# A change to a kernel

A Trainium2 kernel in Tile. Each change is traced through the code before it is run; then its result is given, and at the end why.

## The inputs

From the reference program:

~~~python
D_MODEL = 1024
BATCH = 1
SEQ = 512
DEPTH = 1
N_HEADS_A = 8
HEAD_DIM_A = 64
N_IDX_HEADS = 16
IDX_DIM = 64
TOPK_MAX = 256
N_HEADS_B = 8
QK_NOPE_DIM = 64
QK_ROPE_DIM = 32
V_DIM_B = 64
Q_LORA = 384
KV_LORA = 256
D_MIX = N_HEADS_A * HEAD_DIM_A + N_HEADS_B * V_DIM_B
D_FF = 2816
ROPE_THETA = 10000.0
EPS = 1e-6
Q_BLOCK = 128
PROJ_SIZES = (
    N_HEADS_A * HEAD_DIM_A,
    HEAD_DIM_A,
    HEAD_DIM_A,
    N_IDX_HEADS * IDX_DIM,
    IDX_DIM,
    N_IDX_HEADS,
    Q_LORA,
    KV_LORA,
    QK_ROPE_DIM,
)
D_PROJ = sum(PROJ_SIZES)
kernel_name = "hybrid_dsa_mla_macaron"
_drawn_inputs = setup_inputs
def setup_inputs(seed: int = 0) -> dict:
    key = jax.random.key(seed)
    ks = jax.random.split(key, 20)
    def w(k, shape, fan_in):
        return jax.random.normal(k, shape, jnp.float32) * (fan_in ** -0.5)
    def gain(k, shape):
        return 1.0 + 0.1 * jax.random.normal(k, shape, jnp.float32)
    L = DEPTH
    return {
        "x": jax.random.normal(ks[0], (BATCH, SEQ, D_MODEL), jnp.float32),
        "g_ffn1": gain(ks[1], (L, D_MODEL)),
        "w1_gate": w(ks[2], (L, D_MODEL, D_FF), D_MODEL),
        "w1_up": w(ks[3], (L, D_MODEL, D_FF), D_MODEL),
        "w1_down": w(ks[4], (L, D_FF, D_MODEL), D_FF),
        "g_mix": gain(ks[5], (L, D_MODEL)),
        "w_in": w(ks[6], (L, D_MODEL, D_PROJ), D_MODEL),
        "g_q_lat": gain(ks[7], (L, Q_LORA)),
        "g_kv_lat": gain(ks[8], (L, KV_LORA)),
        "w_uq": w(ks[9], (L, Q_LORA, N_HEADS_B * (QK_NOPE_DIM + QK_ROPE_DIM)), Q_LORA),
        "w_ukv": w(ks[10], (L, KV_LORA, N_HEADS_B * (QK_NOPE_DIM + V_DIM_B)), KV_LORA),
        "w_out": w(ks[11], (L, D_MIX, D_MODEL), D_MIX),
        "g_ffn2": gain(ks[12], (L, D_MODEL)),
        "w2_gate": w(ks[13], (L, D_MODEL, D_FF), D_MODEL),
        "w2_up": w(ks[14], (L, D_MODEL, D_FF), D_MODEL),
        "w2_down": w(ks[15], (L, D_FF, D_MODEL), D_FF),
        "g_final": gain(ks[16], (D_MODEL,)),
    }
def setup_inputs(seed=0):
    import zlib
    import numpy as np
    out = dict(_drawn_inputs(seed))
    spreads = {}
    factors = {'g_q_lat': 5.571, 'g_kv_lat': 3.918, 'g_ffn2': 3.705}
    for name, (base, spread) in spreads.items():
        noise = np.random.default_rng([zlib.crc32(name.encode()), seed]).standard_normal(out[name].shape)
        drawn = base * np.exp(spread * noise) if base else spread * noise
        out[name] = __import__('jax').numpy.asarray(drawn.astype(out[name].dtype))
    for name, factor in factors.items():
        out[name] = (out[name] * factor).astype(out[name].dtype)
    return out
~~~

## The kernel

This version passes the check below. Parts that the changes do not touch are left out, as marked.

~~~python
from contextlib import ExitStack
import concourse.bass as bass
import concourse.tile as tile
from concourse import mybir
from concourse.masks import make_identity
from concourse._compat import with_exitstack
F32 = mybir.dt.float32
F32R = mybir.dt.float32r
AF = mybir.ActivationFunctionType
ALU = mybir.AluOpType
P = 128
T = 512
D = 1024
ND = D // P
FF = 2816
NF = FF // P
NT = T // P
EPS = 1e-6
NEG = -1.0e30
TAKEN = -3.0e38
TOPK = 128
QA0, KA0, VA0, QI0, KI0, WI0, CQ0, CKV0, KR0 = 0, 512, 576, 640, 1664, 1728, 1744, 2128, 2384
class Kernel:
    def __init__(self, ctx, tc):
        self.tc = tc
        self.nc = tc.nc
        pool = lambda name, **k: ctx.enter_context(tc.tile_pool(name=name, bufs=1, **k))
        self.const = pool("const")
        self.resp = pool("resp")
        self.xp = pool("xp")
        self.rawp = pool("rawp")
        self.whp = pool("whp")
        self.psp = pool("psp", space=bass.MemoryType.PSUM)
        self.n = 0
        self.stream = []
        self.loaded = 0
        self.prepared = 0
    def name(self, s):
        self.n += 1
        return f"{s}_{self.n}"
    def ps(self, tag, bufs):
        return self.psp.tile([P, 512], F32, tag=tag, name=self.name(tag), bufs=bufs)
    def acc(self):
        return self.ps("acc", 4)
    def sc(self):
        return self.ps("sc", 2)
    def tr(self):
        return self.ps("tr", 2)
    def xh(self):
        return self.xp.tile([P, T], F32R, tag="xh", name=self.name("xh"), bufs=8)
    def xl(self):
        return self.xp.tile([P, T], F32R, tag="xl", name=self.name("xl"), bufs=8)
    def raw(self):
        return self.rawp.tile([P, 2048], F32, tag="raw", name=self.name("raw"), bufs=2)
    def split(self, hi, lo, src, lo_engine=None):
        self.nc.scalar.activation(hi, src, AF.Copy)
        (lo_engine or self.nc.vector).tensor_tensor(out=lo, in0=src, in1=hi.bitcast(F32), op=ALU.subtract)
    def whl(self):
        t = lambda k: self.whp.tile([P, 1024], F32R, tag="w", name=self.name(k), bufs=6)
        return t("wh"), t("wl")
    def add_weights(self, load, prep):
        self.stream.append([load, prep, None])
        return len(self.stream) - 1
    def weights(self, k, ahead=2, loads_ahead=6):
        n = len(self.stream)
        while self.loaded < min(n, k + loads_ahead + 1):
            if self.stream[self.loaded][0]:
                self.stream[self.loaded][0]()
            self.loaded += 1
        while self.prepared < min(n, k + ahead + 1):
            s = self.stream[self.prepared]
            s[2] = s[1]()
            self.prepared += 1
        return self.stream[k][2]
    def mm3(self, out, wh, wl, xh, xl, first, last):
        mm = self.nc.tensor.matmul
        mm(out, wh, xh, start=first, stop=False)
        mm(out, wh, xl, start=False, stop=False)
        mm(out, wl, xh, start=False, stop=last)
class Norm:
    def __init__(self, k, dim, n, work):
        self.k, self.dim, self.n, self.work = k, dim, n, work
        self.sum, self.i = None, 0
    def add(self, t):
        k, nc = self.k, self.k.nc
        sq = self.work()
        nc.scalar.activation(sq, t, AF.Square)
        self.i += 1
        if self.sum is None:
            self.sum = sq
        elif self.i < self.n:
            nc.gpsimd.tensor_tensor(out=self.sum, in0=self.sum, in1=sq, op=ALU.add)
        else:
            self.last = sq
    def finish(self):
        k, nc = self.k, self.k.nc
        ps = k.tr()
        for t in range(NT):
            for j, s in enumerate((self.sum, self.last)):
                nc.tensor.matmul(ps[:, t:t + 1], s[:, t * P:(t + 1) * P], k.ones, start=(j == 0), stop=(j == 1))
        return rstd_of(k, ps[:, :NT], self.dim)
def rstd_of(k, ms, dim):
    nc = k.nc
    m = k.const.tile([P, NT], F32, tag="ms", name=k.name("ms"), bufs=2)
    nc.scalar.activation(m, ms, AF.Identity, bias=k.eps, scale=1.0 / dim)
    col = k.const.tile([P, NT], F32, tag="rcol", name=k.name("rcol"), bufs=3)
    nc.gpsimd.tensor_tensor(out=col, in0=m, in1=k.mhalf, op=ALU.pow)
    return col
def rows_of(k, col, out):
    nc = k.nc
    pb = k.tr()
    for t in range(NT):
        nc.tensor.matmul(pb[:, t * P:(t + 1) * P], col[:, t:t + 1].to_broadcast([P, P]), k.ident, start=True, stop=True)
    nc.scalar.activation(out, pb, AF.Copy)
    return out
def scaled_split(k, src, g):
    nc = k.nc
    h, l = k.xh(), k.xl()
    nc.scalar.activation(h, src, AF.Copy, scale=g)
    nc.vector.scalar_tensor_tensor(out=l, in0=src, scalar=g, in1=h.bitcast(F32), op0=ALU.mult, op1=ALU.subtract)
    return h, l
def add_ffn_up(k, wg, wu):
    ids = []
# ... lines 124 to 126 left out
        def load(w, key, c=c, cell=cell):
            def f():
                r = k.raw().rearrange("p (d f) -> p d f", d=ND)
                nc.sync.dma_start(r, w[:, c * 256:(c + 1) * 256].rearrange("(d p) f -> p d f", p=P))
                cell[key] = r
            return f
        def prep(key, j, cell=cell):
            def f():
                h, l = k.whl()
                h, l = (x.rearrange("p (d f) -> p d f", d=ND) for x in (h, l))
                k.split(h, l, cell[key][:, :, j * P:(j + 1) * P])
                return h, l
            return f
# ... lines 140 to 143 left out
def ffn_up(k, ids, xs, rows, hT, work):
    nc = k.nc
    out = []
    for ig, iu in ids:
        ps = []
# ... lines 149 to 154 left out
        g = work.tile([P, T], F32, tag="fg", name=k.name("fg"), bufs=2)
        u = work.tile([P, T], F32, tag="fu", name=k.name("fu"), bufs=2)
# ... lines 157 to 164 left out
FGROUPS = [(0, 8), (8, 16), (16, 22)]
def add_down_T(k, w):
    ids = []
# ... lines 168 to 171 left out
            def load(dp=dp, f0=f0, f1=f1, cell=cell):
                r = k.raw()[:, :(f1 - f0) * 256].rearrange("p (f d) -> p f d", f=f1 - f0)
                nc.sync.dma_start(r, w[f0 * P:f1 * P, dp * 256:(dp + 1) * 256].rearrange("(f p) d -> p f d", p=P))
                cell["r"] = r
            def prep(j, f0=f0, f1=f1, cell=cell):
                def f():
                    h, l = k.whl()
                    h, l = (x[:, :(f1 - f0) * P].rearrange("p (f d) -> p f d", f=f1 - f0) for x in (h, l))
                    k.split(h, l, cell["r"][:, :, j * P:(j + 1) * P])
                    return h, l
                return f
            ids.append([k.add_weights(load if j == 0 else None, prep(j)) for j in range(2)])
    return ids
def down_T(k, ids, hs, done):
    it = iter(ids)
    for dp in range(ND // 2):
        ps = [k.acc(), k.acc()]
        for f0, f1 in FGROUPS:
            for j, i in enumerate(next(it)):
                wh, wl = k.weights(i)
                for f in range(f0, f1):
                    k.mm3(ps[j], wh[:, f - f0, :], wl[:, f - f0, :], hs[f][0], hs[f][1], f == 0, f == NF - 1)
        for j in range(2):
            done(2 * dp + j, ps[j])
def add_down(k, w):
    ids = []
    nc = k.nc
    for half in range(2):
        for c0 in range(0, NF, 4):
            c1 = min(NF, c0 + 4)
            cell = {}
            def load(half=half, c0=c0, c1=c1, cell=cell):
                r = k.raw()[:, :(c1 - c0) * 512].rearrange("p (f d) -> p f d", f=c1 - c0)
                nc.sync.dma_start(r, w[c0 * P:c1 * P, half * 512:(half + 1) * 512].rearrange("(f p) d -> p f d", p=P))
                cell["r"] = r
            def prep(f, c0=c0, cell=cell):
                def g():
                    h, l = k.whl()
                    h, l = (x.rearrange("p (f d) -> p f d", f=2) for x in (h, l))
                    k.split(h, l, cell["r"][:, f - c0:f - c0 + 2, :])
                    return h, l
                return g
# ... lines 214 to 218 left out
        ps = [k.acc() for _ in range(NT)]
        mine = [(f, i) for h, f, i in ids if h == half]
# ... lines 221 to 233 left out
def add_mixer_weights(k, w_in, w_uq, w_ukv, w_out):
    nc = k.nc
    ids = {}
    def rows(ap):
        return ap.rearrange("(d p) f -> p d f", p=P)
    def w3(x, a):
        return x.rearrange("p (a b) -> p a b", a=a)
    lo = nc.gpsimd
    cell = {}
    def load_t():
        r = k.raw()[:, :ND * 240].rearrange("p (d f) -> p d f", d=ND)
        nc.sync.dma_start(r[:, :, 0:128], rows(w_in[:, KA0:KA0 + 128]))
        nc.sync.dma_start(r[:, :, 128:208], rows(w_in[:, KI0:KI0 + 80]))
        nc.sync.dma_start(r[:, :, 208:240], rows(w_in[:, KR0:KR0 + 32]))
        cell["t"] = r
    def prep_t(half):
        def f():
            h, l = (w3(x, ND) for x in k.whl())
            o = 32 * half
            for a, b, n in ((0, o, 32), (32, 128 + o, 32), (64, 208 + 16 * half, 16), (80, 192, 16), (96, 64 + o, 32)):
                k.split(h[:, :, a:a + n], l[:, :, a:a + n], cell["t"][:, :, b:b + n])
            return h, l
        return f
    ids["t"] = [k.add_weights(load_t, prep_t(0)), k.add_weights(None, prep_t(1))]
    def rope_chunk(col):
        c = {}
        def load():
            r = k.raw()
            nc.sync.dma_start(w3(r, ND), rows(w_in[:, col:col + 256]))
            c["r"] = r
        def prep(half):
            def f():
                h, l = k.whl()
                src = c["r"].rearrange("p (a b) -> p a b", b=64)[:, :, 32 * half:32 * half + 32]
                k.split(w3(h, 32), w3(l, 32), src, lo)
                return w3(h, ND), w3(l, ND)
            return f
        return [k.add_weights(load, prep(0)), k.add_weights(None, prep(1))]
    ids["qi"] = [rope_chunk(QI0 + 256 * i) for i in range(4)]
    ids["qa"] = [rope_chunk(QA0 + 256 * i) for i in range(2)]
    def plain(col, n):
        c = {}
        def load():
            r = k.raw()[:, :ND * n * P].rearrange("p (d f) -> p d f", d=ND)
            nc.sync.dma_start(r, rows(w_in[:, col:col + n * P]))
            c["r"] = r
        def prep(j):
            def f():
                h, l = (w3(x, ND) for x in k.whl())
                k.split(h, l, c["r"][:, :, j * P:(j + 1) * P], lo)
                return h, l
            return f
        return [k.add_weights(load if j == 0 else None, prep(j)) for j in range(n)]
    ids["lat"] = plain(CQ0, 2) + plain(CQ0 + 256, 2) + plain(CQ0 + 512, 1)
    kv = {}
    def load_kv():
        r = k.raw()
        nc.sync.dma_start(w3(r, 2), rows(w_ukv))
        kv["r"] = r
    def prep_kv(o):
        def f():
            h, l = k.whl()
            src = kv["r"].rearrange("p (a b) -> p a b", b=P)[:, :, o:o + 64]
            k.split(w3(h, 16), w3(l, 16), src, lo)
            return w3(h, 2), w3(l, 2)
        return f
    ids["kv"] = [k.add_weights(load_kv, prep_kv(0)), k.add_weights(None, prep_kv(64))]
    uq = {}
    def load_uq(c):
        def f():
            r = k.raw()[:, :3 * 384]
            nc.sync.dma_start(w3(r, 3), rows(w_uq[:, c * 384:(c + 1) * 384]))
            uq[c] = r.rearrange("p (a h b) -> p a h b", a=3, h=4)
        return f
    def prep_pe():
        h, l = k.whl()
        for half in range(2):
            for c in range(2):
                hv, lv = (x[:, :768].rearrange("p (a s h b) -> p a s h b", a=3, s=2, h=8)[:, :, half, 4 * c:4 * c + 4, :]
                          for x in (h, l))
                k.split(hv, lv, uq[c][:, :, :, 64 + 16 * half:80 + 16 * half], lo)
        return tuple(x[:, :768].rearrange("p (a s b) -> p a s b", a=3, s=2) for x in (h, l))
    def prep_nope(c):
        def f():
            h, l = k.whl()
            hv, lv = (x[:, :768].rearrange("p (a h b) -> p a h b", a=3, h=4) for x in (h, l))
            k.split(hv, lv, uq[c][:, :, :, 0:64], lo)
            return tuple(x[:, :768].rearrange("p (a s b) -> p a s b", a=3, s=2) for x in (h, l))
        return f
    def load_uq_both():
        load_uq(0)()
        load_uq(1)()
# ... lines 326 to 331 left out
def plain_rows(k, w, dp):
    nc = k.nc
    c = {}
    def load():
        r = k.raw().rearrange("p (d f) -> p d f", d=ND)
        nc.sync.dma_start(r, w[:, dp * 256:(dp + 1) * 256].rearrange("(d p) f -> p d f", p=P))
        c["r"] = r
    def prep(j):
        def f():
            h, l = (x.rearrange("p (d f) -> p d f", d=ND) for x in k.whl())
            k.split(h, l, c["r"][:, :, j * P:(j + 1) * P], nc.gpsimd)
            return h, l
        return f
    return [k.add_weights(load if j == 0 else None, prep(j)) for j in range(2)]
def mixer(k, mp, ids, xs, rows1, tabs, g_q, g_kv, row_tile, out_done):
    nc = k.nc
    f32 = lambda: mp.tile([P, T], F32, tag="f", name=k.name("f"), bufs=7)
    f32r = lambda: mp.tile([P, T], F32R, tag="h", name=k.name("h"), bufs=6)
    small = lambda n: mp.tile([P, n], F32, tag=f"s{n}", name=k.name("s"), bufs=6)
    move = nc.sync.dma_start
    def table(src, rows):
        c, s = (mp.tile([P, T], F32, tag="tab", name=k.name("tab"), bufs=2) for _ in range(2))
        nc.sync.dma_start(c, src[0])
        nc.sync.dma_start(s, src[1])
        for t in (c, s):
            nc.gpsimd.tensor_tensor(out=t, in0=t, in1=rows, op=ALU.mult)
        return c, s
    def proj(i, n0=0):
        wh, wl = k.weights(i)
        p = k.acc()[:, n0:]
        for d in range(ND):
            k.mm3(p, wh[:, d, :], wl[:, d, :], xs[d][0][:, n0:], xs[d][1][:, n0:], d == 0, d == ND - 1)
        return p
    def rope(pa, pb, tab, n0=0):
        c, s = (t[:, n0:] for t in tab)
        a1, a2, b1, b2 = (f32()[:, n0:] for _ in range(4))
        nc.vector.tensor_tensor(out=a1, in0=pa, in1=c, op=ALU.mult)
        nc.vector.tensor_tensor(out=b1, in0=pa, in1=s, op=ALU.mult)
        nc.vector.tensor_tensor(out=a2, in0=pb, in1=s, op=ALU.mult)
        nc.vector.tensor_tensor(out=b2, in0=pb, in1=c, op=ALU.mult)
        nc.gpsimd.tensor_tensor(out=a1, in0=a1, in1=a2, op=ALU.subtract)
        nc.gpsimd.tensor_tensor(out=b1, in0=b1, in1=b2, op=ALU.add)
        return a1, b1
    def hl(src, n0=0, eng=None):
        h, l = f32r()[:, n0:], f32r()[:, n0:]
        k.split(h, l, src, eng)
        return h, l
    def mv(dst, src):
        move(dst.bitcast(F32), src.bitcast(F32))
    tk = table(tabs[1], rows1)
    a, b = rope(proj(ids["t"][0]), proj(ids["t"][1]), tk)
    (ah, al), (bh, bl) = hl(a), hl(b)
    kst = lambda nm: mp.tile([P, T], F32R, tag="kst", name=k.name(nm), bufs=4)
    kah, kal, kih, kil = (kst(x) for x in ("kah", "kal", "kih", "kil"))
    for o, hi, lo in ((32, kih, kil), (0, kah, kal)):
        for dst, sa, sb in ((hi, ah, bh), (lo, al, bl)):
            for q in range(4):
                mv(dst[32 * q:32 * q + 32, :], (sa if q % 2 == 0 else sb)[o:o + 32, :])
    kpe = mp.tile([64, T], F32R, tag="kpe", name="kpe", bufs=1)
    for q, s in enumerate((ah, bh, al, bl)):
        mv(kpe[16 * q:16 * q + 16, :], s[64:80, :])
    va = mp.tile([P, NT, P], F32R, tag="va", name="va", bufs=1)
    wt = mp.tile([P, NT, 16], F32, tag="wt", name="wt", bufs=1)
    for half, src in enumerate((a, b)):
# ... lines 396 to 404 left out
    score = {i: mp.tile([P, T], F32, tag="idx", name=f"idx_{i}", bufs=3)[:, :(i + 1) * P] for i in range(1, NT)}
    cm = lambda i: k.cmask[:, 384 - P * i:]
    ta = table(tabs[0], rows1)
    def q_stacks(ab, make, n0=0):
        (ah, al), (bh, bl) = ab
        out = []
        for h in range(4):
            s = make()
            for q, src in enumerate((ah, bh, al, bl)):
                mv(s[32 * q:32 * q + 32, n0:], src[32 * h:32 * h + 32, :])
            out.append(s)
        return out
    def index_heads(c, stacks):
        for j, s in enumerate(stacks):
            h = 4 * c + j
            for i in range(1, NT):
                n = (i + 1) * P
                p = k.sc()[:, :n]
                q = s[:, i * P:(i + 1) * P]
                nc.tensor.matmul(p, q, kih[:, :n], start=True, stop=False)
                nc.tensor.matmul(p, q, kil[:, :n], start=False, stop=True)
                r = f32()[:, :n]
                nc.scalar.activation(r, p, AF.Relu)
                nc.vector.scalar_tensor_tensor(out=score[i], in0=r, scalar=wt[:, i, h:h + 1],
                                               in1=cm(i) if h == 0 else score[i], op0=ALU.mult, op1=ALU.add)
    qst = lambda: mp.tile([P, T], F32R, tag="qst", name=k.name("qst"), bufs=6)
    pending = None
    for c in range(4):
        pa, pb = (proj(i, P) for i in ids["qi"][c])
        a, b = rope(pa, pb, ta, P)
        st = q_stacks((hl(a, P, nc.gpsimd), hl(b, P, nc.gpsimd)), qst, P)
        if pending:
            index_heads(*pending)
        pending = (c, st)
    def topk():
        for i in range(1, NT):
            s = score[i]
            for _ in range(TOPK // 8):
                m8 = small(8)
                nc.vector.max(out=m8, in_=s)
                nc.vector.match_replace(out=s, in_to_replace=m8, in_values=s, imm_value=TAKEN)
                yield
            nc.vector.tensor_scalar(out=s, in0=s, scalar1=TAKEN, scalar2=NEG, op0=ALU.not_equal, op1=ALU.mult)
            yield
    rounds = topk()
    def background(n):
        for _ in range(n):
            next(rounds, None)
    qa = []
    mkqa = lambda: mp.tile([P, T], F32R, tag="qa", name=k.name("qa"), bufs=8)
    for c in range(2):
        pa, pb = (proj(i) for i in ids["qa"][c])
        if pending:
            index_heads(*pending)
            pending = None
        a, b = rope(pa, pb, ta)
        qa += q_stacks((hl(a), hl(b)), mkqa)
        background(4)
    lat = []
    norms = [Norm(k, 384, 3, f32), Norm(k, 256, 2, f32)]
    cols = []
    for j in range(5):
# ... lines 467 to 469 left out
        nm = norms[j >= 3]
        nm.add(x)
        g = g_q[:, j:j + 1] if j < 3 else g_kv[:, j - 3:j - 2]
        h, l = (mp.tile([P, T], F32R, tag="lat", name=k.name("lat"), bufs=10) for _ in range(2))
        nc.scalar.activation(h, x, AF.Copy, scale=g)
# ... lines 475 to 481 left out
    rowsq = rows_of(k, rq, row_tile())
# ... lines 483 to 486 left out
    for pr in range(4):
# ... lines 488 to 491 left out
        if pr == 0:
            pass
    kf = []
    for p in kpairs:
        x = mp.tile([P, T], F32, tag="kf", name=k.name("kf"), bufs=4)
        nc.vector.tensor_tensor(out=x, in0=p, in1=rowskv, op=ALU.mult)
        kf.append(x)
    wv = k.weights(ids["kv"][1])
    vb = []
    for j in range(NT):
        p = k.acc()
# ... lines 503 to 521 left out
    a, b = rope(pab[0], pab[1], tb)
    pe = []
    for src in (a, b):
        h, l = (mp.tile([P, T], F32R, tag="pe", name=k.name("pe"), bufs=4) for _ in range(2))
        k.split(h, l, src)
        pe.append((h, l))
    def finish_half(po, n, dst, odd, tmp):
        top, bot = po[0:64], po[64:128]
        if odd:
            nc.scalar.activation(tmp[64:128], top, AF.Copy)
            nc.vector.tensor_tensor(out=dst[64:128], in0=bot, in1=tmp[64:128], op=ALU.add)
        else:
            nc.scalar.activation(tmp[0:64], bot, AF.Copy)
            nc.vector.tensor_tensor(out=dst[0:64], in0=top, in1=tmp[0:64], op=ALU.add)
    def softmax(p, n, bias, i, st, scale, dst):
        mx, sm = st
        nc.vector.tensor_tensor_reduce(out=dst, in0=p[:, :n], in1=bias, scale=1.0, scalar=-3.0e38, op0=ALU.add, op1=ALU.max,
                                       accum_out=mx)
        nb = small(1)
        nc.vector.tensor_scalar(out=nb, in0=mx, scalar1=-scale, scalar2=None, op0=ALU.mult)
        nc.scalar.activation(dst, dst, AF.Exp, bias=nb, scale=scale, accum_out=sm)
    of = [None] * 8
    def mla_head(h):
        sb = 96.0 ** -0.5
        pr, odd = divmod(h, 2)
        o = 64 * odd
        kh, kl, qh, ql = (k.xh() for _ in range(4))
        khp, klp = kh2[pr]
        qhp, qlp = qh2[pr]
        mv(kh[0:64, :], khp[o:o + 64, :])
        mv(kl[0:64, :], klp[o:o + 64, :])
        mv(kh[64:96, :], kpe[0:32, :])
        mv(kl[64:96, :], kpe[32:64, :])
        mv(qh[0:64, :], qhp[o:o + 64, :])
        mv(ql[0:64, :], qlp[o:o + 64, :])
        for s in range(2):
            mv(qh[64 + 16 * s:80 + 16 * s, :], pe[s][0][16 * h:16 * h + 16, :])
            mv(ql[64 + 16 * s:80 + 16 * s, :], pe[s][1][16 * h:16 * h + 16, :])
        probs = []
        sm = small(4)
        mx = small(4)
        for i in range(NT):
            n = (i + 1) * P
            nn = max(n, 256)
            p = k.sc()
            q0, q1 = qh[:96, i * P:(i + 1) * P], ql[:96, i * P:(i + 1) * P]
            nc.tensor.matmul(p[:, :nn], q0, kh[:96, :nn], start=True, stop=False)
            nc.tensor.matmul(p[:, :nn], q0, kl[:96, :nn], start=False, stop=False)
            nc.tensor.matmul(p[:, :nn], q1, kh[:96, :nn], start=False, stop=True)
            e = f32()[:, :n]
            softmax(p, n, cm(i), i, (mx[:, i:i + 1], sm[:, i:i + 1]), sb, e)
            probs.append(e)
        rc = small(4)
        nc.vector.reciprocal(out=rc, in_=sm)
        for i in range(NT):
            nc.scalar.activation(probs[i], probs[i], AF.Copy, scale=rc[:, i:i + 1])
        po = k.acc()
        for j in range(NT):
            p = k.tr()
            for i in range(j, NT):
                nc.tensor.transpose(p[:, i * P:(i + 1) * P], probs[i][:, j * P:(j + 1) * P], k.ident)
            th, tl = f32r(), f32r()
            if j == 3:
                for t in (th, tl):
                    nc.gpsimd.memset(t[:, 256:384].bitcast(F32), 0.0)
            k.split(th[:, j * P:], tl[:, j * P:], p[:, j * P:])
            c0 = min(j * P, 256)
            v = vb[2 * j + h // 4][:, h % 4, :]
            nc.tensor.matmul(po[:, c0:], v, th[:, c0:], start=(j == 0), stop=False)
            nc.tensor.matmul(po[:, c0:], v, tl[:, c0:], start=False, stop=(j == NT - 1))
        tmp = f32()
        if not odd:
            of[pr] = mp.tile([P, T], F32, tag="kf", name=k.name("of"), bufs=4)
        finish_half(po, T, of[pr], odd, tmp)
        if odd:
            hi, lo = (mp.tile([P, T], F32R, tag="lat", name=k.name("ob"), bufs=10) for _ in range(2))
            k.split(hi, lo, of[pr])
            oT[4 + pr] = (hi, lo)
    oT = [None] * 8
    kh2, qh2 = [None] * 4, [None] * 4
    for pr in range(4):
        wn = k.weights(ids["nope"][pr // 2])
        p = k.acc()
        for a in range(3):
            k.mm3(p, wn[0][:, a, pr % 2, :], wn[1][:, a, pr % 2, :], lat[a][0], lat[a][1], a == 0, a == 2)
        x = f32()
        nc.vector.tensor_tensor(out=x, in0=p, in1=rowsq, op=ALU.mult)
        qh2[pr] = hl(x)
        kh2[pr] = hl(kf[pr])
        for h in (2 * pr, 2 * pr + 1):
            mla_head(h)
            background(4)
    background(60)
    for kt in range(4):
        oT[kt] = (qst(), qst()) if kt < 3 else (kst("oh"), kst("ol"))
    sa = 0.125
    for i in range(NT):
        n = (i + 1) * P
        nn = max(n, 256)
        bias = cm(0) if i == 0 else score[i]
        for g in range(2):
            probs = []
            sm = small(4)
            mx = small(4)
            for h in range(4):
                q = qa[4 * g + h][:, i * P:(i + 1) * P]
                p = k.sc()
                nc.tensor.matmul(p[:, :nn], q, kah[:, :nn], start=True, stop=False)
                nc.tensor.matmul(p[:, :nn], q, kal[:, :nn], start=False, stop=True)
                e = f32()[:, :n]
                softmax(p, n, bias, i, (mx[:, h:h + 1], sm[:, h:h + 1]), sa, e)
                probs.append(e)
            rc = small(4)
            nc.vector.reciprocal(out=rc, in_=sm)
            for h in range(4):
                nc.scalar.activation(probs[h], probs[h], AF.Copy, scale=rc[:, h:h + 1])
            po = k.acc()
            for j in range(i + 1):
                p = k.tr()
                for h in range(4):
                    nc.tensor.transpose(p[:, h * P:(h + 1) * P], probs[h][:, j * P:(j + 1) * P], k.ident)
                th, tl = f32r(), f32r()
                k.split(th, tl, p)
                nc.tensor.matmul(po, va[:, j, :], th, start=(j == 0), stop=False)
                nc.tensor.matmul(po, va[:, j, :], tl, start=False, stop=(j == i))
            tmp = f32()
            o = f32()
            p4 = po.rearrange("p (a b q) -> p a b q", a=2, b=2)
            t4 = tmp.rearrange("p (a b q) -> p a b q", a=2, b=2)
            o4 = o[:, :256].rearrange("p (a q) -> p a q", a=2)
            nc.scalar.activation(t4[0:64, :, 0, :], p4[64:128, :, 0, :], AF.Copy)
# ... lines 653 to 655 left out
            for e in range(2):
                hi, lo = oT[2 * g + e]
                sl = slice(i * P, (i + 1) * P)
                k.split(hi[:, sl], lo[:, sl], o4[:, e, :])
    order = [4, 5, 6, 7, 0, 1, 2, 3]
    for d in range(ND):
        wh, wl = k.weights(ids["out"][d])
        p = k.acc()
        for c, kt in enumerate(order):
# ... lines 665 to 667 left out
def hybrid_layer(ctx: ExitStack, tc: tile.TileContext, a, out):
# ... lines 669 to 673 left out
    mid = add_mixer_weights(k, a["w_in"][0], a["w_uq"][0], a["w_ukv"][0], a["w_out"][0])
# ... lines 675 to 677 left out
    k.ident = const.tile([P, P], F32, name="ident")
    make_identity(nc, k.ident)
    k.ones = const.tile([P, 1], F32, name="ones")
    nc.vector.memset(k.ones, 1.0)
    k.eps = const.tile([P, 1], F32, name="eps")
    nc.vector.memset(k.eps, EPS)
    k.mhalf = const.tile([P, NT], F32, name="mhalf")
    nc.vector.memset(k.mhalf, -0.5)
    ffn = ExitStack()
    fp = ffn.enter_context(tc.tile_pool(name="ffn1", bufs=1))
    hT = lambda: fp.tile([P, T], F32R, tag="hT", name=k.name("hT"), bufs=2 * NF)
    xin = [[None, None] for _ in range(NT)]
    for half in range(2):
        for t in range(NT):
            xt = fp.tile([P, T], F32, tag="hT", name=k.name("x"), bufs=2 * NF)
            nc.sync.dma_start(xt, x[t * P:(t + 1) * P, half * 512:(half + 1) * 512])
            xin[t][half] = xt
    gains = {}
    for nm, n in (("g_ffn1", ND), ("g_mix", ND), ("g_q_lat", 3), ("g_kv_lat", 2), ("g_ffn2", ND)):
        gt = const.tile([P, n], F32, name=nm)
        nc.sync.dma_start(gt, a[nm][0].rearrange("(d p) -> p d", p=P), allow_slow_non_contiguous=True)
        gains[nm] = gt
    k.weights(0)
    res = [k.resp.tile([P, T], F32, name=f"res_{d}") for d in range(ND)]
    xs = []
# ... lines 703 to 708 left out
    ms = const.tile([P, 2, NT], F32, name="ms0")
    for t in range(NT):
        for half in range(2):
            sq = fp.tile([P, T], F32, tag="fg", name=k.name("sq"), bufs=2)
            nc.scalar.activation(sq, xin[t][half], AF.Square, accum_out=ms[:, half, t:t + 1])
    mt = const.tile([P, NT], F32, name="mt0")
    nc.vector.tensor_tensor(out=mt, in0=ms[:, 0, :], in1=ms[:, 1, :], op=ALU.add)
    row_tile = lambda: const.tile([P, T], F32, tag="rows", name=k.name("rows"), bufs=1)
    rows = rows_of(k, rstd_of(k, mt, D), row_tile())
    hs = ffn_up(k, up1, xs, rows, hT, fp)
    xs = []
    norm = Norm(k, D, ND, lambda: fp.tile([P, T], F32, tag="fg", name=k.name("sq"), bufs=2))
    st = {}
    def after_ffn1(d, p):
        nc.vector.scalar_tensor_tensor(out=res[d], in0=p, scalar=0.5, in1=res[d], op0=ALU.mult, op1=ALU.add)
        xs.append(scaled_split(k, res[d], gains["g_mix"][:, d:d + 1]))
        norm.add(res[d])
        if d == ND - 1:
            st["rows"] = rows_of(k, norm.finish(), row_tile())
    down_T(k, dn1, hs, after_ffn1)
    ffn.close()
    mix = ExitStack()
    mp = mix.enter_context(tc.tile_pool(name="mix", bufs=1))
    k.cmask = mp.tile([P, T], F32, name="cmask")
    nc.gpsimd.memset(k.cmask, 0.0)
    nc.gpsimd.affine_select(out=k.cmask, in_=k.cmask, pattern=[[-1, T]], compare_op=ALU.is_ge, fill=NEG, base=384, channel_multiplier=1)
    xs2 = []
    norm2 = Norm(k, D, ND, lambda: mp.tile([P, T], F32, tag="f", name=k.name("sq"), bufs=7))
    def after_mixer(d, p):
        nc.vector.tensor_tensor(out=res[d], in0=p, in1=res[d], op=ALU.add)
        xs2.append(scaled_split(k, res[d], gains["g_ffn2"][:, d:d + 1]))
        norm2.add(res[d])
        if d == ND - 1:
            st["rows2"] = rows_of(k, norm2.finish(), row_tile())
    mixer(k, mp, mid, xs, st["rows"], [(a["tab"][2 * i], a["tab"][2 * i + 1]) for i in range(3)], gains["g_q_lat"], gains["g_kv_lat"],
          row_tile, after_mixer)
    mix.close()
    ffn = ExitStack()
    fp = ffn.enter_context(tc.tile_pool(name="ffn2", bufs=1))
    gfin = fp.tile([P, D], F32, name="gfin")
    nc.sync.dma_start(gfin, a["g_final"].rearrange("(o d) -> o d", o=1).to_broadcast([P, D]))
    hT = lambda: fp.tile([P, T], F32R, tag="hT", name=k.name("hT"), bufs=2 * NF)
# ... lines 751 to 757 left out
    sums = [const.tile([P, 2], F32, name=f"sum_{t}") for t in range(NT)]
    def after_ffn2(half, t, p):
# ... lines 760 to 764 left out
        sq = fp.tile([P, T], F32, tag="fg", name=k.name("sq"), bufs=2)
        nc.scalar.activation(sq, y, AF.Square, accum_out=sums[t][:, half:half + 1])
        if half == 1:
            m = const.tile([P, 1], F32, tag="fm", name=k.name("fm"), bufs=2)
            nc.vector.tensor_tensor(out=m, in0=sums[t][:, 0:1], in1=sums[t][:, 1:2], op=ALU.add)
            m2 = const.tile([P, 1], F32, tag="fm2", name=k.name("fm"), bufs=2)
            nc.vector.tensor_scalar(out=m2, in0=m, scalar1=1.0 / D, scalar2=EPS, op0=ALU.mult, op1=ALU.add)
            r = const.tile([P, 1], F32, tag="fr", name=k.name("fr"), bufs=2)
# ... lines 773 to 779 left out
_INS = ["x", "g_ffn1", "w1_gate", "w1_up", "w1_down", "g_mix", "w_in", "g_q_lat", "g_kv_lat", "w_uq", "w_ukv", "w_out",
        "g_ffn2", "w2_gate", "w2_up", "w2_down", "g_final"]
def _tables():
    import numpy as np
    def freqs(dim):
        return np.float32(10000.0) ** (-np.arange(0, dim, 2, dtype=np.float32) / np.float32(dim))
    pos = np.arange(T, dtype=np.float32)
    fa, fb = freqs(64), freqs(32)
    ang_a = np.tile(fa, 4)[:, None] * pos[None, :]
    ang_k = np.concatenate([fa, fa, fb])[:, None] * pos[None, :]
    ang_b = np.tile(fb, 8)[:, None] * pos[None, :]
# ... lines 791 to 794 left out
def kernel(**inputs):
# ... lines 796 to 804 left out
    for name, v in given.items():
        arrays[f"in_{name}_dram"] = v
        aps[name] = nc.dram_tensor(f"in_{name}_dram", v.shape, _mybir.dt.from_np(v.dtype), kind="ExternalInput").ap()
    out = nc.dram_tensor("out_0_dram", (1, T, D), _mybir.dt.float32, kind="ExternalOutput").ap()
# ... lines 809 to 813 left out
~~~

## The check

Each version is built for the chip and then run in the instruction-level simulator with its race detector on. The run must end, and the outputs must be finite and agree with the reference within bounds. A version can fail by a data race, a semaphore race, a deadlock, NaN or inf, wrong values, a read of memory that it has not written, or a refusal by the build. The simulator fills memory that was never written with NaN and refuses most reads of bytes that still belong to an earlier tile. Tile gives a tile its slot at its first write; tiles of one tag take their slots in the order in which the code first writes them, while other ready work may be reordered; a deadlock over slots is found when the kernel is built. The race detector takes semaphore waits and drains, with what follows from them, as order. Queue order serves between TensorE's matmuls and transposes, except in the row-tile case below; on another engine it does not order a compute instruction's write after an earlier compute instruction's read, whatever the distance. It also counts as data races, when nothing orders them, two engines on one PSUM bank and 32-partition quadrant, reads included; two matmuls from different row tiles of one tiling mode into one bank and quadrant; and two Pool instructions in which different Q7 cores both read or both write the same 16 partitions, the cores being counted from each operand's start partition. A wait on an engine's compute instruction covers its earlier compute instructions. Most reads of SBUF or PSUM bytes last written under another tensor's name are refused, padding included.

## Change 1, to the kernel above

~~~diff
--- before.py
+++ after.py
@@ -41,11 +41,8 @@
     def ps(self, tag, bufs):
         return self.psp.tile([P, 512], F32, tag=tag, name=self.name(tag), bufs=bufs)
     def acc(self):
-        return self.ps("acc", 4)
-    def sc(self):
-        return self.ps("sc", 2)
-    def tr(self):
-        return self.ps("tr", 2)
+        return self.ps("ps", 8)
+    sc = tr = acc
     def xh(self):
         return self.xp.tile([P, T], F32R, tag="xh", name=self.name("xh"), bufs=8)
     def xl(self):
@@ -343,14 +340,16 @@
             return h, l
         return f
     return [k.add_weights(load if j == 0 else None, prep(j)) for j in range(2)]
-def mixer(k, mp, ids, xs, rows1, tabs, g_q, g_kv, row_tile, out_done):
-    nc = k.nc
-    f32 = lambda: mp.tile([P, T], F32, tag="f", name=k.name("f"), bufs=7)
-    f32r = lambda: mp.tile([P, T], F32R, tag="h", name=k.name("h"), bufs=6)
+def mixer(k, mp, mix, ids, xs, rows1, tabs, g_q, g_kv, row_tile, out_done):
+    nc = k.nc
+    proj_scope = ExitStack()
+    pp = proj_scope.enter_context(k.tc.tile_pool(name="proj", bufs=1))
+    f32 = lambda: pp.tile([P, T], F32, tag="f", name=k.name("f"), bufs=7)
+    f32r = lambda: pp.tile([P, T], F32R, tag="h", name=k.name("h"), bufs=6)
     small = lambda n: mp.tile([P, n], F32, tag=f"s{n}", name=k.name("s"), bufs=6)
     move = nc.sync.dma_start
     def table(src, rows):
-        c, s = (mp.tile([P, T], F32, tag="tab", name=k.name("tab"), bufs=2) for _ in range(2))
+        c, s = (pp.tile([P, T], F32, tag="tab", name=k.name("tab"), bufs=3) for _ in range(2))
         nc.sync.dma_start(c, src[0])
         nc.sync.dma_start(s, src[1])
         for t in (c, s):
@@ -381,8 +380,8 @@
     tk = table(tabs[1], rows1)
     a, b = rope(proj(ids["t"][0]), proj(ids["t"][1]), tk)
     (ah, al), (bh, bl) = hl(a), hl(b)
-    kst = lambda nm: mp.tile([P, T], F32R, tag="kst", name=k.name(nm), bufs=4)
-    kah, kal, kih, kil = (kst(x) for x in ("kah", "kal", "kih", "kil"))
+    kah, kal = (mp.tile([P, T], F32R, name=nm) for nm in ("kah", "kal"))
+    kih, kil = (pp.tile([P, T], F32R, name=nm) for nm in ("kih", "kil"))
     for o, hi, lo in ((32, kih, kil), (0, kah, kal)):
         for dst, sa, sb in ((hi, ah, bh), (lo, al, bl)):
             for q in range(4):
@@ -427,7 +426,7 @@
                 nc.scalar.activation(r, p, AF.Relu)
                 nc.vector.scalar_tensor_tensor(out=score[i], in0=r, scalar=wt[:, i, h:h + 1],
                                                in1=cm(i) if h == 0 else score[i], op0=ALU.mult, op1=ALU.add)
-    qst = lambda: mp.tile([P, T], F32R, tag="qst", name=k.name("qst"), bufs=6)
+    qst = lambda: pp.tile([P, T], F32R, tag="qst", name=k.name("qst"), bufs=5)
     pending = None
     for c in range(4):
         pa, pb = (proj(i, P) for i in ids["qi"][c])
@@ -450,16 +449,8 @@
     def background(n):
         for _ in range(n):
             next(rounds, None)
-    qa = []
-    mkqa = lambda: mp.tile([P, T], F32R, tag="qa", name=k.name("qa"), bufs=8)
-    for c in range(2):
-        pa, pb = (proj(i) for i in ids["qa"][c])
-        if pending:
-            index_heads(*pending)
-            pending = None
-        a, b = rope(pa, pb, ta)
-        qa += q_stacks((hl(a), hl(b)), mkqa)
-        background(4)
+    if pending:
+        index_heads(*pending)
     lat = []
     norms = [Norm(k, 384, 3, f32), Norm(k, 256, 2, f32)]
     cols = []
@@ -493,7 +484,7 @@
             pass
     kf = []
     for p in kpairs:
-        x = mp.tile([P, T], F32, tag="kf", name=k.name("kf"), bufs=4)
+        x = mp.tile([P, T], F32, tag="kf", name=k.name("kf"), bufs=8)
         nc.vector.tensor_tensor(out=x, in0=p, in1=rowskv, op=ALU.mult)
         kf.append(x)
     wv = k.weights(ids["kv"][1])
@@ -522,130 +513,141 @@
     a, b = rope(pab[0], pab[1], tb)
     pe = []
     for src in (a, b):
-        h, l = (mp.tile([P, T], F32R, tag="pe", name=k.name("pe"), bufs=4) for _ in range(2))
+        h, l = (mp.tile([P, T], F32R, tag="kf", name=k.name("pe"), bufs=8) for _ in range(2))
         k.split(h, l, src)
         pe.append((h, l))
-    def finish_half(po, n, dst, odd, tmp):
-        top, bot = po[0:64], po[64:128]
-        if odd:
-            nc.scalar.activation(tmp[64:128], top, AF.Copy)
-            nc.vector.tensor_tensor(out=dst[64:128], in0=bot, in1=tmp[64:128], op=ALU.add)
-        else:
-            nc.scalar.activation(tmp[0:64], bot, AF.Copy)
-            nc.vector.tensor_tensor(out=dst[0:64], in0=top, in1=tmp[0:64], op=ALU.add)
-    def softmax(p, n, bias, i, st, scale, dst):
-        mx, sm = st
-        nc.vector.tensor_tensor_reduce(out=dst, in0=p[:, :n], in1=bias, scale=1.0, scalar=-3.0e38, op0=ALU.add, op1=ALU.max,
-                                       accum_out=mx)
-        nb = small(1)
+    qa = []
+    mkqa = lambda: mp.tile([P, T], F32R, tag="qa", name=k.name("qa"), bufs=8)
+    for c in range(2):
+        pa, pb = (proj(i) for i in ids["qa"][c])
+        a, b = rope(pa, pb, ta)
+        qa += q_stacks((hl(a), hl(b)), mkqa)
+        background(4)
+    oT = [None] * 8
+    proj_scope.close()
+    ap = mix.enter_context(k.tc.tile_pool(name="attn", bufs=1))
+    f32 = lambda: ap.tile([P, T], F32, tag="f", name=k.name("f"), bufs=3)
+    f32r = lambda: ap.tile([P, T], F32R, tag="h", name=k.name("h"), bufs=8)
+    k.work = f32
+    def prob(n):
+        return (ap.tile([P, 256], F32, tag="p1", name=k.name("p"), bufs=6) if n <= 256 else
+                ap.tile([P, T], F32, tag="p2", name=k.name("p"), bufs=8))[:, :n]
+    def softmax(scores, scale):
+        mx, sm, nb, rc = (small(4) for _ in range(4))
+        out = []
+        for c, (p, bias) in enumerate(scores):
+            n = bias.shape[1]
+            e = prob(n)
+            nc.vector.tensor_tensor_reduce(out=e, in0=p[:, :n], in1=bias, scale=1.0, scalar=-3.0e38, op0=ALU.add, op1=ALU.max,
+                                           accum_out=mx[:, c:c + 1])
+            out.append(e)
         nc.vector.tensor_scalar(out=nb, in0=mx, scalar1=-scale, scalar2=None, op0=ALU.mult)
-        nc.scalar.activation(dst, dst, AF.Exp, bias=nb, scale=scale, accum_out=sm)
-    of = [None] * 8
-    def mla_head(h):
-        sb = 96.0 ** -0.5
-        pr, odd = divmod(h, 2)
-        o = 64 * odd
-        kh, kl, qh, ql = (k.xh() for _ in range(4))
-        khp, klp = kh2[pr]
-        qhp, qlp = qh2[pr]
-        mv(kh[0:64, :], khp[o:o + 64, :])
-        mv(kl[0:64, :], klp[o:o + 64, :])
-        mv(kh[64:96, :], kpe[0:32, :])
-        mv(kl[64:96, :], kpe[32:64, :])
-        mv(qh[0:64, :], qhp[o:o + 64, :])
-        mv(ql[0:64, :], qlp[o:o + 64, :])
-        for s in range(2):
-            mv(qh[64 + 16 * s:80 + 16 * s, :], pe[s][0][16 * h:16 * h + 16, :])
-            mv(ql[64 + 16 * s:80 + 16 * s, :], pe[s][1][16 * h:16 * h + 16, :])
-        probs = []
-        sm = small(4)
-        mx = small(4)
-        for i in range(NT):
+        for c, e in enumerate(out):
+            nc.scalar.activation(e, e, AF.Exp, bias=nb[:, c:c + 1], scale=scale, accum_out=sm[:, c:c + 1])
+        nc.vector.reciprocal(out=rc, in_=sm)
+        for c, e in enumerate(out):
+            nc.vector.tensor_scalar(out=e, in0=e, scalar1=rc[:, c:c + 1], scalar2=None, op0=ALU.mult)
+        return out
+    class Mla:
+        scale = 96.0 ** -0.5
+        of = None
+        def __init__(self, h):
+            self.h = h
+        def gather(self):
+            h = self.h
+            pr, odd = divmod(h, 2)
+            if not odd:
+                wn = k.weights(ids["nope"][pr // 2])
+                p = k.acc()
+                for a in range(3):
+                    k.mm3(p, wn[0][:, a, pr % 2, :], wn[1][:, a, pr % 2, :], lat[a][0], lat[a][1], a == 0, a == 2)
+                x = f32()
+                nc.vector.tensor_tensor(out=x, in0=p, in1=rowsq, op=ALU.mult)
+                Mla.q = [f32r(), f32r()]
+                k.split(*Mla.q, x)
+                Mla.k = [f32r(), f32r()]
+                k.split(*Mla.k, kf[pr])
+            o = 64 * odd
+            self.st = kh, kl, qh, ql = [k.xh() for _ in range(4)]
+            for dst, src in zip(self.st, Mla.k + Mla.q):
+                mv(dst[0:64, :], src[o:o + 64, :])
+            mv(kh[64:96, :], kpe[0:32, :])
+            mv(kl[64:96, :], kpe[32:64, :])
+            for s in range(2):
+                for e, dst in enumerate((qh, ql)):
+                    mv(dst[64 + 16 * s:80 + 16 * s, :], pe[s][e][16 * h:16 * h + 16, :])
+        def score(self):
+            kh, kl, qh, ql = self.st
+            out = []
+            for i in range(NT):
+                nn = max((i + 1) * P, 256)
+                p = k.sc()
+                q0, q1 = (q[:96, i * P:(i + 1) * P] for q in (qh, ql))
+                nc.tensor.matmul(p[:, :nn], q0, kh[:96, :nn], start=True, stop=False)
+                nc.tensor.matmul(p[:, :nn], q0, kl[:96, :nn], start=False, stop=False)
+                nc.tensor.matmul(p[:, :nn], q1, kh[:96, :nn], start=False, stop=True)
+                out.append((p, cm(i)))
+            self.probs = softmax(out, self.scale)
+        def apply(self):
+            h, probs = self.h, self.probs
+            pr, odd = divmod(h, 2)
+            po = k.acc()
+            for j in range(NT):
+                p = k.tr()
+                for i in range(j, NT):
+                    nc.tensor.transpose(p[:, i * P:(i + 1) * P], probs[i][:, j * P:(j + 1) * P], k.ident)
+                th, tl = f32r(), f32r()
+                if j == 3:
+                    for t in (th, tl):
+                        nc.gpsimd.memset(t[:, 256:384].bitcast(F32), 0.0)
+                k.split(th[:, j * P:], tl[:, j * P:], p[:, j * P:])
+                c0 = min(j * P, 256)
+                v = vb[2 * j + h // 4][:, h % 4, :]
+                nc.tensor.matmul(po[:, c0:], v, th[:, c0:], start=(j == 0), stop=False)
+                nc.tensor.matmul(po[:, c0:], v, tl[:, c0:], start=False, stop=(j == NT - 1))
+            tmp = f32()
+            if not odd:
+                Mla.of = mp.tile([P, T], F32, tag="kf", name=k.name("of"), bufs=8)
+            of = Mla.of
+            top, bot = slice(0, 64), slice(64, 128)
+            mine, other = (bot, top) if odd else (top, bot)
+            nc.scalar.activation(tmp[mine], po[other], AF.Copy)
+            nc.vector.tensor_tensor(out=of[mine], in0=po[mine], in1=tmp[mine], op=ALU.add)
+            if odd:
+                oT[4 + pr] = tuple(mp.tile([P, T], F32R, tag="lat", name=k.name("ob"), bufs=10) for _ in range(2))
+                k.split(*oT[4 + pr], of)
+    class Dsa:
+        scale = 0.125
+        def __init__(self, i, g):
+            self.i, self.g = i, g
+        def gather(self):
+            if self.i == 0:
+                for kt in (2 * self.g, 2 * self.g + 1):
+                    oT[kt] = tuple(mp.tile([P, T], F32R, tag="kf", name=k.name("oa"), bufs=8) for _ in range(2))
+        def score(self):
+            i = self.i
             n = (i + 1) * P
             nn = max(n, 256)
-            p = k.sc()
-            q0, q1 = qh[:96, i * P:(i + 1) * P], ql[:96, i * P:(i + 1) * P]
-            nc.tensor.matmul(p[:, :nn], q0, kh[:96, :nn], start=True, stop=False)
-            nc.tensor.matmul(p[:, :nn], q0, kl[:96, :nn], start=False, stop=False)
-            nc.tensor.matmul(p[:, :nn], q1, kh[:96, :nn], start=False, stop=True)
-            e = f32()[:, :n]
-            softmax(p, n, cm(i), i, (mx[:, i:i + 1], sm[:, i:i + 1]), sb, e)
-            probs.append(e)
-        rc = small(4)
-        nc.vector.reciprocal(out=rc, in_=sm)
-        for i in range(NT):
-            nc.scalar.activation(probs[i], probs[i], AF.Copy, scale=rc[:, i:i + 1])
-        po = k.acc()
-        for j in range(NT):
-            p = k.tr()
-            for i in range(j, NT):
-                nc.tensor.transpose(p[:, i * P:(i + 1) * P], probs[i][:, j * P:(j + 1) * P], k.ident)
-            th, tl = f32r(), f32r()
-            if j == 3:
-                for t in (th, tl):
-                    nc.gpsimd.memset(t[:, 256:384].bitcast(F32), 0.0)
-            k.split(th[:, j * P:], tl[:, j * P:], p[:, j * P:])
-            c0 = min(j * P, 256)
-            v = vb[2 * j + h // 4][:, h % 4, :]
-            nc.tensor.matmul(po[:, c0:], v, th[:, c0:], start=(j == 0), stop=False)
-            nc.tensor.matmul(po[:, c0:], v, tl[:, c0:], start=False, stop=(j == NT - 1))
-        tmp = f32()
-        if not odd:
-            of[pr] = mp.tile([P, T], F32, tag="kf", name=k.name("of"), bufs=4)
-        finish_half(po, T, of[pr], odd, tmp)
-        if odd:
-            hi, lo = (mp.tile([P, T], F32R, tag="lat", name=k.name("ob"), bufs=10) for _ in range(2))
-            k.split(hi, lo, of[pr])
-            oT[4 + pr] = (hi, lo)
-    oT = [None] * 8
-    kh2, qh2 = [None] * 4, [None] * 4
-    for pr in range(4):
-        wn = k.weights(ids["nope"][pr // 2])
-        p = k.acc()
-        for a in range(3):
-            k.mm3(p, wn[0][:, a, pr % 2, :], wn[1][:, a, pr % 2, :], lat[a][0], lat[a][1], a == 0, a == 2)
-        x = f32()
-        nc.vector.tensor_tensor(out=x, in0=p, in1=rowsq, op=ALU.mult)
-        qh2[pr] = hl(x)
-        kh2[pr] = hl(kf[pr])
-        for h in (2 * pr, 2 * pr + 1):
-            mla_head(h)
-            background(4)
-    background(60)
-    for kt in range(4):
-        oT[kt] = (qst(), qst()) if kt < 3 else (kst("oh"), kst("ol"))
-    sa = 0.125
-    for i in range(NT):
-        n = (i + 1) * P
-        nn = max(n, 256)
-        bias = cm(0) if i == 0 else score[i]
-        for g in range(2):
-            probs = []
-            sm = small(4)
-            mx = small(4)
+            out = []
             for h in range(4):
-                q = qa[4 * g + h][:, i * P:(i + 1) * P]
+                q = qa[4 * self.g + h][:, i * P:(i + 1) * P]
                 p = k.sc()
                 nc.tensor.matmul(p[:, :nn], q, kah[:, :nn], start=True, stop=False)
                 nc.tensor.matmul(p[:, :nn], q, kal[:, :nn], start=False, stop=True)
-                e = f32()[:, :n]
-                softmax(p, n, bias, i, (mx[:, h:h + 1], sm[:, h:h + 1]), sa, e)
-                probs.append(e)
-            rc = small(4)
-            nc.vector.reciprocal(out=rc, in_=sm)
-            for h in range(4):
-                nc.scalar.activation(probs[h], probs[h], AF.Copy, scale=rc[:, h:h + 1])
+                out.append((p, cm(0) if i == 0 else score[i]))
+            self.probs = softmax(out, self.scale)
+        def apply(self):
+            i, g = self.i, self.g
             po = k.acc()
             for j in range(i + 1):
                 p = k.tr()
                 for h in range(4):
-                    nc.tensor.transpose(p[:, h * P:(h + 1) * P], probs[h][:, j * P:(j + 1) * P], k.ident)
+                    nc.tensor.transpose(p[:, h * P:(h + 1) * P], self.probs[h][:, j * P:(j + 1) * P], k.ident)
                 th, tl = f32r(), f32r()
                 k.split(th, tl, p)
                 nc.tensor.matmul(po, va[:, j, :], th, start=(j == 0), stop=False)
                 nc.tensor.matmul(po, va[:, j, :], tl, start=False, stop=(j == i))
-            tmp = f32()
-            o = f32()
+            tmp, o = f32(), f32()
             p4 = po.rearrange("p (a b q) -> p a b q", a=2, b=2)
             t4 = tmp.rearrange("p (a b q) -> p a b q", a=2, b=2)
             o4 = o[:, :256].rearrange("p (a q) -> p a q", a=2)
@@ -657,6 +659,17 @@
                 hi, lo = oT[2 * g + e]
                 sl = slice(i * P, (i + 1) * P)
                 k.split(hi[:, sl], lo[:, sl], o4[:, e, :])
+    units = [Mla(h) for h in range(8)] + [Dsa(i, g) for i in range(NT) for g in range(2)]
+    for u in range(-2, len(units)):
+        if 0 <= u + 2 < len(units):
+            units[u + 2].gather()
+        if 0 <= u + 1 < len(units):
+            if u + 1 == 10:
+                background(60)
+            units[u + 1].score()
+        if u >= 0:
+            units[u].apply()
+        background(4)
     order = [4, 5, 6, 7, 0, 1, 2, 3]
     for d in range(ND):
         wh, wl = k.weights(ids["out"][d])
@@ -733,14 +746,14 @@
     nc.gpsimd.memset(k.cmask, 0.0)
     nc.gpsimd.affine_select(out=k.cmask, in_=k.cmask, pattern=[[-1, T]], compare_op=ALU.is_ge, fill=NEG, base=384, channel_multiplier=1)
     xs2 = []
-    norm2 = Norm(k, D, ND, lambda: mp.tile([P, T], F32, tag="f", name=k.name("sq"), bufs=7))
+    norm2 = Norm(k, D, ND, lambda: k.work())
     def after_mixer(d, p):
         nc.vector.tensor_tensor(out=res[d], in0=p, in1=res[d], op=ALU.add)
         xs2.append(scaled_split(k, res[d], gains["g_ffn2"][:, d:d + 1]))
         norm2.add(res[d])
         if d == ND - 1:
             st["rows2"] = rows_of(k, norm2.finish(), row_tile())
-    mixer(k, mp, mid, xs, st["rows"], [(a["tab"][2 * i], a["tab"][2 * i + 1]) for i in range(3)], gains["g_q_lat"], gains["g_kv_lat"],
+    mixer(k, mp, mix, mid, xs, st["rows"], [(a["tab"][2 * i], a["tab"][2 * i + 1]) for i in range(3)], gains["g_q_lat"], gains["g_kv_lat"],
           row_tile, after_mixer)
     mix.close()
     ffn = ExitStack()
~~~

### Trace

1. Hunks in order.
   - PSUM: tags `acc` (4), `sc` (2) and `tr` (2) become one tag `ps` with 8 bufs.
   - `mixer` takes `mix` and opens a pool `proj`. Tags `f` (7), `h` (6) and `tab` (2 to 3) move there.
   - `kst` (4) becomes `kah`/`kal` in `mp` and `kih`/`kil` in `proj`. `qst` goes from 6 to 5 in `proj`.
   - The `qa` loop leaves its place before the `lat` loop; only `index_heads(*pending)` stays.
   - Tag `kf` goes from 4 to 8, and the `pe` tiles join it. The `qa` loop reappears after `pe`.
   - `proj` closes and `attn` opens (`f` 3, `h` 8, `p1` 6, `p2` 8). Attention becomes `Mla`/`Dsa` units in a three-stage pipeline.
   - `norm2` uses `k.work`, and the `mixer` call passes `mix`. `add_mixer_weights` has no hunk.

2. PSUM: `[P, 512]` F32 is one 2 KiB bank. Before, 4+2+2 = 8 banks; now 8. The space fits. First writes of all three former tags now form a single sequence.

3. SBUF change. `mp` loses `f` 14, `h` 12, `tab` 4, `kst` 8, `qst` 12 and `pe` 8 KiB. It gains `kah`/`kal` 4 and `kf` +8. `proj` adds 14+12+6+4+10 = 46 KiB. That is -58+12+46 = 0. `attn`, with `f` 6, `h` 16, `p1` 6 and `p2` 16, takes 44 KiB after `proj` closes. The peak does not grow over the passing version, so no space refusal follows.

4. `qst` with 5 slots: can the index loop stall? Trip c=0 writes four stacks. Trip c=1 writes its first into the fifth slot, and its second waits for head 0 of `index_heads(0, ...)`. Those matmuls need stacks of c=0, already gathered, and `ps` banks after the c=1 projections, which `rope` releases. Nothing there needs the second stack of c=1, so the wait ends.

5. Moving `qa`: which weight tiles does it read, and when are they written? `weights` walks `self.stream` strictly in order: `while self.prepared < min(n, k + ahead + 1)` with `ahead=2`. The stream order is set by `add_mixer_weights`: `ids["t"]`, then `ids["qi"]` (8 entries), then `ids["qa"] = [rope_chunk(QA0 + 256 * i) for i in range(2)]` (4 entries), then `ids["lat"]` (5), then `ids["kv"]` (2). `rope_chunk` calls `add_weights` at once, so the position is fixed there. The left-out lines 326 to 331 come after these appends, and the diff leaves this function alone.

6. The slots: `whl` uses tag `w` with `bufs=6`, two tiles per entry, hence three entries live at once. Number the entries qi0..qi7, qa0..qa3, lat0..lat4, kv0, kv1.
   - At `weights(qi0)`, entries up to qi2 are prepared. At qi3, up to qi5; each new pair replaces a pair whose projection has been traced earlier.
   - At `weights(qi7)`, qa0 and qa1 are prepared. The three pairs are qi7, qa0, qa1.
   - In the old code the next call was for qa0: qa2 replaces qi7. The call for qa1 then prepares qa3 over qa0, whose matmuls precede. That works.
   - In the new code the next calls are in the `lat` loop, whose `proj` line is left out. The printed `wv = k.weights(ids["kv"][1])` still stands ahead of the moved `qa` loop and prepares everything up to kv1 and two beyond.
   - So qa2 replaces qi7, qa3 needs qa0's pair, and lat0, lat1, ..., kv1 queue behind it on the same tag.

7. What frees qa0's pair? Only its last readers, the `mm3` calls of `pa, pb = (proj(i) for i in ids["qa"][c])`, traced after the `pe` splits. `k.weights` in that `proj` returns the stored `s[2]`; it prepares nothing again. So qa0's release waits for the moved qa projection, while qa3's first write waits for that release, and kv1's first write comes after qa3's in tag order.

8. Could the scheduler pull the qa0 matmuls forward, since `xs` and qa0 are ready? Their output is `k.acc()`, now tag `ps`, and tiles of one tag are first written in code order. The vb loop, `for j in range(NT): p = k.acc()`, comes before the qa projections. Its matmul lines are partly left out, but `wv`, fetched just before the loop, is what the values need. Those tiles cannot get a first write until kv1 is split, hence not until qa3 is, hence not until qa0 is read. The qa0 accumulator stands behind them. The cycle is: qa3's split, qa0's release, qa0's matmuls, the qa0 bank behind the vb banks, the kv1 weights, qa3's split. More PSUM banks do not break it, since the order within the tag still binds.

9. Could it instead be a stale read, with kv1 overwriting qa0's pair? Slot release depends on all traced accessors, the late `mm3` calls among them, so the later writer waits and does not overwrite. The raw buffers add to it: tag `raw` has 2 bufs, and the second qa chunk stays held until qa3 is split.

10. Remaining places, briefly.
   - `xs` is now read after the `lat` and vb work. Whether left-out lines reuse `xh`/`xl` slots there cannot be seen, and nothing rests on it.
   - `kf`: four kf and four pe tiles fill 8 slots. `Mla.of` takes kf slots freed by `k.split(*Mla.k, kf[pr])`; the oa tiles are first written in `Dsa.apply`, after the last `Mla.gather` read `pe`.
   - `h` with 8 slots: pairs 0 and 1 of `Mla.q`/`Mla.k` fill it at u=0. `apply` of unit 0 waits for the gather DMAs of unit 1, issued earlier in the code.
   - top-k takes 3 × 17 = 51 steps. `background(60)` runs before `units[10]`, the first `Dsa` with `i == 1`, so `score` is complete there.
   - The new in-place `tensor_scalar` reads `rc` per partition from SBUF, a legal VectorE scalar operand.

11. The operands seen are legal and the space unchanged. The fault met first is the weight stream: `qa` is consumed after `lat` and `kv` but prepared before them, with three pairs of slots for four qa entries alone. It holds on every schedule that respects the tag order. The forecast is a cycle over slots found when the kernel is built, a deadlock.

Verdict before the run: it deadlocks (chance of passing: 4 in 100).

### Result

The version deadlocked.

~~~text
DeadlockException: Deadlock detected!
Tile wh_589_3378 (needed by I-3380, InstActivation from kernel.py::53) is waiting for a slot of tag 'w' of pool 'whp' (bufs=6); all of that tag's slots are held by wh_518_3128, wh_521_3157, wh_587_3374, wl_519_3129, wl_522_3158, wl_588_3375.
Tile raw_584_3368 (needed by I-3369, InstDMACopy from kernel.py::275) is waiting for a slot of tag 'raw' of pool 'rawp' (bufs=2); all of that tag's slots are held by raw_474_2956, raw_517_3126.
Tile tab_684_3772 (needed by I-3774, InstDMACopy from kernel.py::354) is waiting for a slot of tag 'tab' of pool 'proj' (bufs=3); all of that tag's slots are held by tab_410_2682, tab_411_2683, tab_683_3771.
Tile xh_741_4047 (needed by I-4055, InstDMACopy from kernel.py::379) is waiting for a slot of tag 'xh' of pool 'xp' (bufs=8); all of that tag's slots are held by xh_311_1950, xh_314_1957, xh_334_2129, xh_337_2137, xh_357_2309, xh_360_2317, xh_380_2507, xh_383_2515.
If the tiles on a line above must be live at the same time, raise bufs= for their tag or give some of them another tag.
  line 822, in kernel: with _tile.TileContext(nc) as tc:
~~~

## Trying a fix

Steps 6 to 8 found it: `wh_589` is qa3, behind the held pairs `wh_518`, `wh_521` and `wh_587`. The late loop also keeps `ta` (`tab_410`, `tab_411`), blocking `tab_684`. Consuming `qa` before `lat` cures both; moving its stream entries would need left-out lines and a fourth table slot.

~~~diff
--- before.py
+++ after.py
@@ -452,4 +452,11 @@
     if pending:
         index_heads(*pending)
+    qa = []
+    mkqa = lambda: mp.tile([P, T], F32R, tag="qa", name=k.name("qa"), bufs=8)
+    for c in range(2):
+        pa, pb = (proj(i) for i in ids["qa"][c])
+        a, b = rope(pa, pb, ta)
+        qa += q_stacks((hl(a), hl(b)), mkqa)
+        background(4)
     lat = []
     norms = [Norm(k, 384, 3, f32), Norm(k, 256, 2, f32)]
@@ -517,11 +524,4 @@
         k.split(h, l, src)
         pe.append((h, l))
-    qa = []
-    mkqa = lambda: mp.tile([P, T], F32R, tag="qa", name=k.name("qa"), bufs=8)
-    for c in range(2):
-        pa, pb = (proj(i) for i in ids["qa"][c])
-        a, b = rope(pa, pb, ta)
-        qa += q_stacks((hl(a), hl(b)), mkqa)
-        background(4)
     oT = [None] * 8
     proj_scope.close()
~~~

The weight pairs are again consumed in stream order, and `ta` and `xs` get their last `qa` reads before `tb` and the `xh` gathers need slots. No tag grows, so the space total stays. The remaining risk is in the new attention pipeline, which the deadlock hid: `p1` with 6 slots makes one `Dsa` score wait for the previous unit's transposes, and `h`, `kf` and `ps` are shared. Each such wait appears to end, so a pass is likely. Chance of passing: 82 in 100.

The patched version passed the check.

The run confirms that moving the loop before `lat` clears the deadlock for the check; the patched version was not run on a chip. The patch cures the fault and keeps the pools, single PSUM tag and units, giving up only the late `qa` loop. The sentence on `ta` and `tb` rests partly on left-out lines, where `tb` is made. The wait on `p1` arises at three `Dsa` scores, `units[9]` to `units[11]`, not at one.

## Why change 1 failed

A stream that prepares in append order must be consumed in that order once more entries wait than its slots hold, if the late reads stand behind work that needs the waiting entries, as the qa0 bank here stands behind the vb banks in tag order. The rule comes from `while self.prepared < min(n, k + ahead + 1)` in `weights`, from the order of first writes within a tag and from slot release after the last reader. Before the change, `qa` was used at its stream position, and `ta` likely had its last read before the third table needed slots.

On a chip. The build stops while the instructions are being ordered, so no program exists and nothing reaches a chip.

The trace in hindsight. The forecast of the trace was right, and steps 6 to 8 decided it. The space sums (58, 12, 46, 44 KiB) and 3 × 17 = 51 hold.

Step 8 closed the cycle through vb lines partly left out; the lat accumulators likely block earlier. Step 1 noted `tab` going to 3, yet no step tested it. The table wait is likely a second cycle. No run tested it apart from the first, but three slots suffice in the patched version. The waiting `xh` tile is not the left-out reuse that step 10 doubted: line 379 is the copy in `mv`, which fits the later `Mla.gather`, so it is likely a consequence.

To carry over. When a consumer loop is moved in a kernel that prefetches through an in-order stream, compare the stream's append order with the new order of use, entry by entry, against the slots. Do the same for every other tag whose tiles the moved loop releases, such as the tables here.
